# A change to a kernel

A Trainium2 kernel in raw Bass. Each change is traced through the code before it is run; then its result is given, and at the end why.

## The inputs

From the reference program:

~~~python
D_MODEL = 1024
BATCH = 1
SEQ = 256
DEPTH = 2
MIX_A = 512
SGU_GROUPS = 4
SGU_DG = MIX_A // SGU_GROUPS
CHUNK = 128
N_Q_HEADS = 8
N_KV_HEADS = 2
HEAD_DIM = 64
GQ = N_Q_HEADS // N_KV_HEADS
MIX_B = N_Q_HEADS * HEAD_DIM
MIX_WIDTH = MIX_A + MIX_B
WINDOW = 128
BLOCK = 128
N_BUCKETS = 32
MAX_DISTANCE = 128
D_FF = 2816
IN_COLS = 2 * MIX_A + MIX_B + 2 * N_KV_HEADS * HEAD_DIM
EPS = 1e-6
NEG_INF = -1e30
kernel_name = "hybrid_sgu_swa_macaron_encoder"
_drawn_inputs = setup_inputs
def setup_inputs(seed: int = 0) -> dict:
    key = jax.random.key(seed)
    ks = jax.random.split(key, 20)
    f = jnp.float32
    nrm = lambda k, shape, scale: jax.random.normal(k, shape, f) * scale
    gain = lambda k, shape: 1.0 + 0.05 * jax.random.normal(k, shape, f)
    return {
        "x": jax.random.normal(ks[0], (BATCH, SEQ, D_MODEL), f),
        "ffn1_norm": gain(ks[1], (DEPTH, D_MODEL)),
        "ffn1_w_in": nrm(ks[2], (DEPTH, D_MODEL, 2 * D_FF), D_MODEL ** -0.5),
        "ffn1_w_out": nrm(ks[3], (DEPTH, D_FF, D_MODEL), D_FF ** -0.5),
        "mix_norm": gain(ks[4], (DEPTH, D_MODEL)),
        "w_mix_in": nrm(ks[5], (DEPTH, D_MODEL, IN_COLS), D_MODEL ** -0.5),
        "sgu_norm": gain(ks[6], (DEPTH, MIX_A)),
        "sgu_w": nrm(ks[7], (DEPTH, SGU_GROUPS, CHUNK, CHUNK), 0.5 * CHUNK ** -0.5),
        "sgu_b": gain(ks[8], (DEPTH, SGU_GROUPS, CHUNK)),
        "q_norm": gain(ks[9], (DEPTH, HEAD_DIM)),
        "k_norm": gain(ks[10], (DEPTH, HEAD_DIM)),
        "sink": nrm(ks[11], (DEPTH, N_Q_HEADS), 0.5),
        "rel_bias": nrm(ks[12], (N_BUCKETS, N_Q_HEADS), 0.5),
        "w_mix_out": nrm(ks[13], (DEPTH, MIX_WIDTH, D_MODEL), MIX_WIDTH ** -0.5),
        "ffn2_norm": gain(ks[14], (DEPTH, D_MODEL)),
        "ffn2_w_in": nrm(ks[15], (DEPTH, D_MODEL, 2 * D_FF), D_MODEL ** -0.5),
        "ffn2_w_out": nrm(ks[16], (DEPTH, D_FF, D_MODEL), D_FF ** -0.5),
    }
def setup_inputs(seed=0):
    import zlib
    import numpy as np
    out = dict(_drawn_inputs(seed))
    spreads = {}
    factors = {'sgu_norm': 3.929, 'q_norm': 8.0, 'k_norm': 8.0, 'sink': 8.0}
    for name, (base, spread) in spreads.items():
        noise = np.random.default_rng([zlib.crc32(name.encode()), seed]).standard_normal(out[name].shape)
        drawn = base * np.exp(spread * noise) if base else spread * noise
        out[name] = __import__('jax').numpy.asarray(drawn.astype(out[name].dtype))
    for name, factor in factors.items():
        out[name] = (out[name] * factor).astype(out[name].dtype)
    return out
~~~

## The kernel

This version passes the check below. Parts that the changes do not touch are left out, as marked.

~~~python
from contextlib import ExitStack
import numpy as np
import concourse.bass as bass
from concourse import mybir
F32 = mybir.dt.float32
F32R = mybir.dt.float32r
BF16 = mybir.dt.bfloat16
ACT = mybir.ActivationFunctionType
ALU = mybir.AluOpType
AX_X = mybir.AxisListType.X
P = 128
EPS = 1e-6
NEG_INF = -1e30
WINDOW = 128
N_BUCKETS = 32
MAX_DISTANCE = 128
SLOTS = 6
RAW = 3
UNIT = 2048
FC = 256
LAYER_POS = 78
EMPTY = 44
BIAS_AFTER = 10
LAYER_UNITS = LAYER_POS - 1
FFN_BASE = (0, 45)
POS_KV, POS_Q, POS_V, POS_U, POS_OUT = 33, 34, 36, 38, 40
OUT_TILES = (4, 6, 0, 2)
RAW_UNITS = tuple(len([p for p in range(LAYER_POS) if p % RAW == r and p != EMPTY]) for r in range(RAW))
def nth(p):
    return p if p < EMPTY else p - 1
def pos_in(f, c, u):
    return FFN_BASE[f] + (u if c == 0 else 3 * c - 1 + u)
def pos_out(f, c):
    return FFN_BASE[f] + (3 * c + 4 if c < 10 else 32)
def bucket_of(rel):
    nb = N_BUCKETS // 2
    n = np.abs(rel)
    exact = nb // 2
    large = exact + (np.log(np.maximum(n, 1).astype(np.float32) / exact)
                     / np.log(MAX_DISTANCE / exact) * (nb - exact)).astype(np.int32)
    return (rel > 0).astype(np.int32) * nb + np.where(n < exact, n, np.minimum(large, nb - 1))
def by_tokens(v):
    return v.rearrange("p k (i n) -> p k i n", n=32)
def by_channel(v):
    return v.rearrange("p (i k n) -> p k i n", i=4, n=32)
def h_as_loaded(v, kk):
    return v.rearrange("p (i t k n) -> p k t i n", i=4, t=2, k=2)[:, kk, :, :, :]
def h_as_tokens(v):
    return v.rearrange("p (t i n) -> p t i n", t=2, i=4)
def runs_of_buckets():
    rel = np.arange(-WINDOW, WINDOW + 1)
    b = bucket_of(rel)
    cuts = [0] + [i for i in range(1, len(b)) if b[i] != b[i - 1]] + [len(b)]
    return [(int(rel[a]), int(rel[z - 1]) + 1, int(b[a])) for a, z in zip(cuts, cuts[1:])]
FILLS = ["k0", "k1", "q0", "q1", "p0a", "p0b", "p1a", "p1b", "p2a", "p2b", "p3a", "p3b"]
ROW_HALVES = (slice(0, 64), slice(64, 128))
BY_ACT = [n for n in FILLS if not n.endswith("b")]
BY_DVE = [n for n in FILLS if n.endswith("b") or n[0] in "kq"]
PROJ = ["KV", "Q", "V", "U"]
TAKEN = ["KV0", "KV1", "Q0", "Q1", "V0", "V1", "U0", "U1"]
NORMED = ["K0", "K1", "Q0", "Q1", "V0", "V1"]
def encoder(nc, x, ffn1_norm, ffn1_w_in, ffn1_w_out, mix_norm, w_mix_in, sgu_norm, sgu_w, sgu_b,
            q_norm, k_norm, sink, rel_bias, w_mix_out, ffn2_norm, ffn2_w_in, ffn2_w_out, out):
    _, S, D = x.shape
    DEPTH = ffn1_w_in.shape[0]
    DFF = ffn1_w_out.shape[1]
    NCH = DFF // FC
    MIX_A = sgu_norm.shape[1]
    NG = sgu_w.shape[1]
    HD = q_norm.shape[1]
    NH = sink.shape[1]
    KT = D // P
# ... lines 73 to 79 left out
    RELS = 2 * S - 1
    COPIES = 16
    x_rows = nc.dram_tensor("x_rows", (2, P, D // 2), F32, kind="Internal").ap()
    h_rows = nc.dram_tensor("h_rows", (P, 2 * FC), F32, kind="Internal").ap()
    a_rows = nc.dram_tensor("a_rows", (DEPTH, 2, P, MIX_A), F32, kind="Internal").ap()
    bias_rows = nc.dram_tensor("bias_rows", (NH, COPIES, RELS), F32, kind="Internal").ap()
    with ExitStack() as ctx:
        def sb(name, shape, dt=F32):
            return ctx.enter_context(nc.sbuf_tensor(name, shape, dt))
        def bank(name):
            return ctx.enter_context(nc.psum_tensor(name, [P, 512], F32))
        def sem(name):
            return ctx.enter_context(nc.semaphore(name))
# ... lines 93 to 96 left out
        xT = sb("xT", [P, KT, 2, S], F32R)
        xT_hi, xT_lo = xT[:, :, 0, :], xT[:, :, 1, :]
        hT_hi = sb("hT_hi", [P, 2, 2, S], F32R)
        hT_lo = sb("hT_lo", [P, 2, 2, S], F32R)
# ... lines 101 to 105 left out
        sc = sb("sc", [P, 2, 4, S])
        xg, x_turns = [sc[:, i, :, :].rearrange("p (a b) n -> p a (b n)", a=2) for i in range(2)]
        bias = sb("bias", [P, NH, 3 * P])
        qs = sb("qs", [P, 2, MIX_A])
# ... lines 110 to 118 left out
        sq = sb("sq", [P, MIX_A])
# ... lines 120 to 123 left out
        NROW = 60
# ... lines 125 to 127 left out
        G_Q, G_K, G_B = 3 * KT, 3 * KT + 1, 3 * KT + 2
# ... lines 129 to 143 left out
        U = [bank("U0"), bank("U1")]
        TR = [bank("TR0"), bank("TR1")]
        GU = (U, TR)
        acc = [[bank("C0"), bank("C1")], [bank("D0"), bank("D1")]]
        C0, C1 = acc[0]
        PROJ_BANK = {"KV0": U[0], "KV1": U[1], "Q0": C0, "Q1": C1, "V0": U[0], "V1": U[1],
                     "U0": acc[1][0], "U1": U[0]}
        PV, SG = acc[1][1], U[1]
        HT = {0: [C1, acc[1][1]], 10: TR}
        x_loaded = [sem("x_loaded0"), sem("x_loaded1")]
# ... lines 154 to 161 left out
        consts_ready = sem("consts_ready")
        rows_T = sem("rows_T")
        gain_taken = sem("gain_taken")
        first_loaded = [sem("first_loaded0"), sem("first_loaded1")]
# ... lines 166 to 188 left out
        x_back = [sem("x_back0"), sem("x_back1")]
        xg_done = sem("xg_done")
        xT_hi_done = sem("xT_hi_done")
        xT_lo_done = sem("xT_lo_done")
        ms_done = sem("ms_done")
# ... lines 194 to 224 left out
        def n_unit(L, p, j=0):
            return L * LAYER_UNITS + j * 6 + (nth(p) + 1)
        def n_used(L, p, j=0):
            return L * LAYER_UNITS + j * 6 + (SLOTS + nth(p) + 1)
        def n_slot_free(L, p, j=0):
            if p < SLOTS:
                return L * LAYER_UNITS + (p + 1)
            return n_used(L, p - SLOTS if p - SLOTS != EMPTY else p - 2 * SLOTS, j)
        def n_raw_free(L, p, j=0):
            if p < RAW:
                return L * LAYER_UNITS + (p + 1)
            q = p - RAW if p - RAW != EMPTY else p - 2 * RAW
            return L * LAYER_UNITS + j * 6 + (RAW + nth(q) + 1)
        def n_loaded(L, p, j=0):
            k = p // RAW - (1 if p > EMPTY and p % RAW == EMPTY % RAW else 0)
            return L * (32 * RAW_UNITS[p % RAW]) + j * 64 + 32 * (k + 1)
        def n_ffn(L, f, c, t, j=0):
            return L * (4 * NCH) + j * 4 + (2 * NCH * f + 2 * c + t + 1)
        def n_gu(L, f, c, j=0):
            return L * (2 * NCH) + j * 2 + (NCH * f + c + 1)
        def n_turned(L, f, c, j=0):
            return L * (2 * (NCH - 1)) + j * 2 + ((NCH - 1) * f + c)
        def by_trip(L, f, c):
            return c != 10 and (c > 0 or L > 0 or f > 0)
        def n_hT(L, f, c, t):
            return 2 * (2 * L + f) + (2 if c == 10 else 0) + t + 1
        def n_tran(L, q, t, half):
            return L * 12 + (4 * q + 2 * t + half + 1)
        def n_xT_psum(L, q, t, half):
            before = {(0, 0): 0, (0, 1): 4, (0, 2): 8, (0, 3): 10, (1, 1): 12, (1, 2): 16}
            return before[L, q] + 2 * t + half + 1
        def n_trip(L, f):
            return 2 * L + f - 1
        def n_x_new(L, ph, t, half):
            return L * 12 + (4 * (ph + 1) + 2 * t + half + 1)
        def n_inv(L, q, t):
            return L * 6 + (2 * q + t + 1)
        def n_of(L, names, name):
            return L * len(names) + (names.index(name) + 1)
        block = ctx.enter_context(nc.Block())
        @block.sync
        def _(sp):
            def load(L, p, parts, j=0):
                sp.wait_ge(lo_ready, n_raw_free(L, p, j))
                sp.sem_inc(turns_sp, 1)
                dst = raw[:, p % RAW, :]
                for d, s in parts(dst):
                    sp.dma_start(d, s).then_inc(unit_loaded[p % RAW], 16)
            def load_in(L, f, c, u, j=0):
                def parts(dst):
                    d = dst.rearrange("p (k g n) -> p k g n", k=4, g=2)
                    for g in range(2):
                        cols = bass.ds(j * (2 * FC) + (g * DFF + c * FC), FC)
                        yield d[:, :, g, :], w_in[f][bass.ds(L, 1), :, 4 * u:4 * u + 4, cols][0]
                load(L, pos_in(f, c, u), parts, j)
            def load_first(L, u, parts=(0, 1)):
                if 0 in parts:
                    sp.wait_ge(lo_ready, n_raw_free(L, u))
                    sp.sem_inc(turns_sp, 1)
                d = raw[:, u, :].rearrange("p (k g n) -> p k g n", k=4, g=2)
                for part in parts:
                    landed, ks = (first_loaded, unit_loaded)[part][u], slice(2 * part, 2 * part + 2)
                    for g in range(2):
                        sp.dma_start(d[:, ks, g, :], w_in[0][L, :, 4 * u + 2 * part:4 * u + 2 * part + 2,
                                                             g * DFF:g * DFF + FC]).then_inc(landed, 16)
            def load_out(L, f, c, j=0):
                def parts(dst):
                    for kk in range(2):
                        yield (dst[:, kk * D:(kk + 1) * D],
                               w_out[f][bass.ds(L, 1), :, bass.ds(j * 4 + (2 * c + kk), 1), :][0, :, 0, :])
                load(L, pos_out(f, c), parts, j)
            def load_mix(L, p, col, width, k0):
                def parts(dst):
                    n = UNIT // width // 2
                    d = dst.rearrange("p (k n) -> p k n", n=width)
                    for i in range(2):
                        yield (d[:, i * n:(i + 1) * n, :],
                               mix_in[bass.ds(L, 1), :, k0 + i * n:k0 + (i + 1) * n, col:col + width][0])
                load(L, p, parts)
            def load_mix_out(L, i):
                def parts(dst):
                    for kk in range(2):
                        yield dst[:, kk * D:(kk + 1) * D], mix_out[bass.ds(L, 1), :, OUT_TILES[i] + kk, :][0]
                load(L, POS_OUT + i, parts)
            def store_a(L, t):
                sp.wait_ge(a_turned, L * 2 + (t + 1))
                sp.dma_start(a_rows[L, t], qs[:, t, :]).then_inc(a_stored, 16)
            def load_a(L, t):
                sp.wait_ge(a_stored, L * 32 + 16 * (t + 1))
                for j in range(4):
                    src = bass.AP(a_rows.tensor, (2 * L + t) * P * MIX_A + j * P,
                                  [[MIX_A, 32], [32 * MIX_A, 4], [1, P]])
                    sp.dma_start(gv[32 * j:32 * j + 32, t, :].rearrange("p (i n) -> p i n", i=4), src
                                 ).then_inc(a_loaded[t], 16)
            def store_h(L, f, c, j=0):
                sp.wait_ge(h_turned, n_turned(L, f, c, j))
                sp.dma_start(h_rows, h_turns).then_inc(h_stored, 16)
            def load_h(L, f, c, j=0):
                sp.wait_ge(h_stored, 16 * n_turned(L, f, c, j))
                for g in range(4):
                    src = bass.AP(h_rows.tensor, g * P, [[2 * FC, 32], [32 * 2 * FC, 4], [1, P]])
                    sp.dma_start(h_cols[32 * g:32 * g + 32, :].rearrange("p (i n) -> p i n", i=4), src
                                 ).then_inc(h_loaded, 16)
            def trip_of_x(n):
# ... lines 329 to 331 left out
                for half in range(2):
                    sp.wait_ge(x_stored[half], 16 * (n + 1))
                    for g in range(4):
                        src = bass.AP(x_rows.tensor, half * P * 512 + g * P, [[512, 32], [32 * 512, 4], [1, P]])
                        sp.dma_start(xg[32 * g:32 * g + 32, half, :].rearrange("p (i n) -> p i n", i=4), src
                                     ).then_inc(x_back[half], 16)
            def ffn_weights(L, f, after):
                def chunk(c, j=0):
                    load_in(L, f, c + 1, 0, j)
                    load_in(L, f, c + 1, 1, j)
                    if c >= 2:
                        store_h(L, f, c - 1, j)
                        load_h(L, f, c - 1, j)
                    load_out(L, f, c, j)
# ... lines 346 to 398 left out
            def step(ins):
                nonlocal steps
                steps += 1
                ins.then_inc(pool_step, 1)
                pool.wait_ge(pool_step, steps)
# ... lines 404 to 408 left out
            def rsqrt(L, dst, src, tmp, n, width):
                pool.sem_inc(turns_pool, 1)
                step(pool.tensor_scalar(tmp, src, 1.0 / n, EPS, ALU.mult, ALU.add))
                return pool.tensor_tensor(dst, tmp, mhalf[:, 0:width], ALU.pow)
            def inverse_rms(L, q, t):
                pool.wait_ge(ms_done, n_inv(L, q, t))
                rsqrt(L, inv[:, t:t + 1], ms[:, t:t + 1], mean[:, 30 + t:31 + t], D, 1).then_inc(inv_done, 1)
            def norm(L, name, c0, groups, n):
                pool.wait_ge(sums_done, n_of(L, NORMED, name))
                rsqrt(L, rstd[:, c0:c0 + groups], sums[:, c0:c0 + groups], mean[:, c0:c0 + groups], n,
                      groups).then_inc(rstd_done, 1)
# ... lines 420 to 464 left out
        def _(act):
            def split(L, p, j=0):
                act.wait_ge(unit_loaded[p % RAW], n_loaded(L, p, j))
                act.wait_ge(units_used, n_slot_free(L, p, j))
                act.activation(w_hi[:, p % SLOTS, :], raw[:, p % RAW, :], ACT.Copy).then_inc(hi_ready, 1)
            def split_first(L, p):
                act.wait_ge(first_loaded[p], 32 * (L + 1))
                act.wait_ge(units_used, n_slot_free(L, p))
                act.activation(w_hi[:, p, 0:UNIT // 2], raw[:, p, 0:UNIT // 2], ACT.Copy).then_inc(half_hi, 1)
            def split_rest(L, p):
                act.wait_ge(unit_loaded[p], n_loaded(L, p))
                act.activation(w_hi[:, p, UNIT // 2:], raw[:, p, UNIT // 2:], ACT.Copy).then_inc(hi_ready, 1)
# ... lines 477 to 486 left out
            def take_hT(L, f, c, t):
                act.wait_ge(hT_psum, n_hT(L, f, c, t))
                act.activation(hT_hi[:, 0, :, t * P:(t + 1) * P],
                               HT[c][t][:, 0:FC].rearrange("p (k n) -> p k n", k=2), ACT.Copy).then_inc(hT_hi_done, 1)
            def round_h(L, f, c, j=0):
                act.wait_ge(h_loaded, 64 * n_turned(L, f, c, j))
                for kk in range(2):
                    act.activation(h_as_tokens(hT_hi[:, c % 2, kk, :]), h_as_loaded(h_cols, kk), ACT.Copy
                                   ).then_inc(hT_hi_done, 1)
            def sum_squares(L, ph, t):
                if ph < 0:
                    act.wait_ge(x_loaded[t], 16)
                else:
                    act.wait_ge(x_new, n_x_new(L, ph, t, 1))
                if ph >= 0 or t == 1:
                    act.wait_ge(ms_done, n_inv(L, ph + 1, t) - 1)
                act.activation(sq[:, :].bitcast(BF16), xs[:, t, :], ACT.Square, accum_out=ms[:, t:t + 1]).then_inc(ms_done, 1)
            def take_xT_back(L, q):
                for half in range(2):
                    act.wait_ge(xg_done, n_tran(L, q, 1, half))
                    ks = slice(4 * half, 4 * half + 4)
                    act.activation(by_tokens(xT_hi[:, ks, P:2 * P]), by_channel(xg[:, half, :]), ACT.Copy
                                   ).then_inc(xT_hi_done, 1)
            def take_xT(L, q, t, halves=(0, 1)):
                for half in halves:
                    act.wait_ge(xg_done, n_tran(L, q, t, half))
                    act.activation(xT_hi[:, 4 * half:4 * half + 4, t * P:(t + 1) * P],
                                   xg[:, half, :].rearrange("p (k n) -> p k n", k=4), ACT.Copy).then_inc(xT_hi_done, 1)
            def ffn(L, f, after):
                def chunk(c, j=0):
                    split(L, pos_in(f, c + 1, 0), j)
                    if c >= 2:
                        round_h(L, f, c - 1, j)
                    if c != 1:
                        split(L, pos_in(f, c + 1, 1), j)
                    silu(L, f, c, 0, j)
                    silu(L, f, c, 1, j)
                    if c == 1:
                        if by_trip(L, f, 0):
                            round_h(L, f, 0)
                        split(L, pos_in(f, 2, 1))
                    split(L, pos_out(f, c), j)
                split(L, pos_in(f, 1, 0))
                if L == 0 and f == 0:
                    silu(L, f, 0, 0)
                    sum_squares(0, -1, 1)
                    silu(L, f, 0, 1)
                    split(L, pos_in(f, 1, 1))
                    split(L, pos_out(f, 0))
                else:
                    if f == 1:
                        sum_squares(L, 1, 1)
                    else:
                        sum_squares(L - 1, 2, 1)
                    split(L, pos_in(f, 1, 1))
                    silu(L, f, 0, 0)
                    take_xT_back(L, 2 * f)
                    split(L, pos_out(f, 0))
                    silu(L, f, 0, 1)
                if not by_trip(L, f, 0):
                    take_hT(L, f, 0, 0)
                    take_hT(L, f, 0, 1)
                chunk(1)
                with act.Fori(0, 4) as j:
                    chunk(2, j)
                    chunk(3, j)
                split(L, pos_out(f, 10))
                round_h(L, f, 9)
                silu(L, f, 10, 0)
                if after is not None:
                    split(L, after[0])
                elif L < DEPTH - 1:
                    split_first(L + 1, 0)
                    split_rest(L + 1, 0)
                take_hT(L, f, 10, 0)
                if after is not None:
                    split(L, after[1])
                elif L < DEPTH - 1:
                    split_first(L + 1, 1)
                    split_rest(L + 1, 1)
                silu(L, f, 10, 1)
                take_hT(L, f, 10, 1)
                if after is None and L == DEPTH - 1:
                    act.wait_ge(x_new, n_x_new(L, 2, 1, 1) + 1)
                    act.dma_start(out_tiles[1][:, 768:1024], xs[:, 1, 768:1024]).then_inc(stored, 16)
                    return
                sum_squares(L, 2 * f, 0)
                if after is None:
                    if L < DEPTH - 1:
                        take_xT(L, 3, 0)
                else:
                    take_xT(L, 1, 0)
                    split(L, after[2])
                if after is not None:
                    sum_squares(L, 2 * f, 1)
            def take(L, name, dst, func, width):
                t = int(name[-1])
                if t == 0:
                    act.wait_ge(proj_ready, n_of(L, PROJ, name[:-1]))
                else:
                    last = {"KV": POS_KV, "Q": POS_Q + 1, "V": POS_V + 1, "U": POS_U + 1}[name[:-1]]
                    act.wait_ge(units_used, n_used(L, last))
                if name[:-1] == "KV":
                    act.wait_ge(inv_done, n_inv(L, 1, t))
                act.activation(dst, PROJ_BANK[name][:, 0:width], func, scale=inv[:, t:t + 1]).then_inc(proj_taken, 1)
            def take_squares(L, name, n):
                t = int(name[-1])
                if name == "K0":
                    act.wait_ge(ms_done, n_inv(L, 1, 1))
                else:
                    act.wait_ge(sums_done, n_of(L, NORMED, NORMED[NORMED.index(name) - 1]))
                act.activation(sq[:, 0:n], PROJ_BANK[name.replace("K", "KV")][:, 0:n], ACT.Square,
                               scale=inv[:, t:t + 1]).then_inc(sq_done, 1)
            def squares_v(L, t):
                act.wait_ge(sums_done, n_of(L, NORMED, NORMED[NORMED.index(f"V{t}") - 1]))
                act.wait_ge(proj_taken, n_of(L, TAKEN, f"V{t}"))
                act.activation(sq[:, :], gv[:, t, :], ACT.Square).then_inc(sq_done, 1)
            def evacuate(L, name, dst, width=512, scale=1.0):
                n = FILLS.index(name)
                act.wait_ge(tr_filled, n_of(L, FILLS, name))
                src = TR[n % 2][:, 0:width]
                if len(dst.shape) == 3:
                    src = src.rearrange("p (k n) -> p k n", k=dst.shape[1])
                act.activation(dst, src, ACT.Copy, scale=scale).then_inc(tr_act, 1)
            def take_o(L, t):
                act.wait_ge(pv_ready, L * 4 + (2 * t + 2))
                act.activation(xT_hi[:, 4:8, t * P:(t + 1) * P], PV[:, :].rearrange("p (k n) -> p k n", k=4),
                               ACT.Copy).then_inc(o_hi_done, 1)
            def take_a(L, t):
                act.wait_ge(a_loaded[t], (L + 1) * 64)
                act.activation(by_tokens(xT_hi[:, 0:4, t * P:(t + 1) * P]), by_channel(gv[:, t, :]),
                               ACT.Copy).then_inc(a_hi_done, 1)
            def exps(L, r):
                t, half = divmod(r, 2)
                act.wait_ge(scores_biased, L * 4 + (r + 1))
                for i in range(4):
                    c = t * NH + 4 * half + i
                    act.activation(sc[:, r % 2, i, :], sc[:, r % 2, i, :], ACT.Exp, bias=nmx[:, c:c + 1],
                                   accum_out=den[:, c:c + 1])
                c = t * NH + 4 * half
                act.activation(esink[:, c:c + 4], sd[:, c:c + 4], ACT.Exp).then_inc(probs_ready, 1)
            act.dma_start(rows[0:2 * KT, :], ffn1_norm.rearrange("l (k p) -> (l k) p", p=P)).then_inc(gain_loaded, 16)
            take_xT(0, 0, 0, (0,))
            split_first(0, 0)
            take_xT(0, 0, 0, (1,))
            split_rest(0, 0)
            split_first(0, 1)
            sum_squares(0, -1, 0)
            for L in range(DEPTH):
                if L == 0:
                    take_xT(0, 0, 1)
                    split_rest(0, 1)
                ffn(L, 0, [POS_KV, POS_Q, POS_Q + 1])
                take_xT(L, 1, 1)
                take(L, "KV0", kv[:, 0, :], ACT.Copy, 4 * HD)
                take_squares(L, "K0", 2 * HD)
                split(L, POS_V)
                split(L, POS_V + 1)
                take(L, "KV1", kv[:, 1, :], ACT.Copy, 4 * HD)
                take_squares(L, "K1", 2 * HD)
                split(L, POS_U)
                take(L, "Q0", qs[:, 0, :], ACT.Copy, MIX_A)
                take_squares(L, "Q0", MIX_A)
                evacuate(L, "k0", kT_hi[:, :, 0:P], 2 * P, gcur[:, G_K:G_K + 1])
                evacuate(L, "k1", kT_hi[:, :, P:2 * P], 2 * P, gcur[:, G_K:G_K + 1])
                evacuate(L, "q0", qT_hi[:, 0, :, :], 512, gcur[:, G_Q:G_Q + 1])
                take(L, "Q1", qs[:, 1, :], ACT.Copy, MIX_A)
                take_squares(L, "Q1", MIX_A)
                split(L, POS_U + 1)
                exps(L, 0)
                evacuate(L, "q1", qT_hi[:, 1, :, :], 512, gcur[:, G_Q:G_Q + 1])
                take(L, "V0", gv[:, 0, :], ACT.Gelu_apprx_tanh, MIX_A)
                squares_v(L, 0)
                exps(L, 1)
                evacuate(L, "p0a", p_halves[0])
                take(L, "V1", gv[:, 1, :], ACT.Gelu_apprx_tanh, MIX_A)
                squares_v(L, 1)
                exps(L, 2)
                evacuate(L, "p1a", p_halves[0])
                exps(L, 3)
                evacuate(L, "p2a", p_halves[0])
                take_o(L, 0)
                take(L, "U0", qs[:, 0, :], ACT.Gelu_apprx_tanh, MIX_A)
                split(L, POS_OUT)
                evacuate(L, "p3a", p_halves[0])
                split(L, POS_OUT + 1)
                take(L, "U1", qs[:, 1, :], ACT.Gelu_apprx_tanh, MIX_A)
                take_o(L, 1)
                split(L, POS_OUT + 2)
                split(L, POS_OUT + 3)
                take_a(L, 0)
                split(L, FFN_BASE[1])
                take_a(L, 1)
                split(L, FFN_BASE[1] + 1)
                sum_squares(L, 1, 0)
                take_xT(L, 2, 0)
                ffn(L, 1, None)
        @block.vector
        def _(dve):
            steps = 0
            def step(ins):
                nonlocal steps
                steps += 1
                ins.then_inc(dve_step, 1)
                dve.wait_ge(dve_step, steps)
            def split(L, p, j=0):
                dve.wait_ge(hi_ready, n_unit(L, p, j))
                dve.tensor_tensor(w_lo[:, p % SLOTS, :], raw[:, p % RAW, :], w_hi[:, p % SLOTS, :].bitcast(F32),
                                  ALU.subtract).then_inc(lo_ready, 1)
            def split_first(L, p):
                dve.wait_ge(half_hi, L * 2 + (p + 1))
                dve.tensor_tensor(w_lo[:, p, 0:UNIT // 2], raw[:, p, 0:UNIT // 2], w_hi[:, p, 0:UNIT // 2].bitcast(F32),
                                  ALU.subtract).then_inc(half_lo, 1)
            def split_rest(L, p):
                dve.wait_ge(hi_ready, n_unit(L, p))
                dve.tensor_tensor(w_lo[:, p, UNIT // 2:], raw[:, p, UNIT // 2:], w_hi[:, p, UNIT // 2:].bitcast(F32),
                                  ALU.subtract).then_inc(lo_ready, 1)
            def multiply(L, f, c, t, j=0):
                dve.wait_ge(silu_done, n_ffn(L, f, c, t, j))
                up, silu_ = GU[c % 2][t][:, FC:2 * FC], gate[:, t, :]
                if not by_trip(L, f, c):
                    dve.scalar_tensor_tensor(out=h[:, t, :], in0=up, scalar=0.5, in1=silu_, op0=ALU.mult, op1=ALU.mult
                                             ).then_inc(h_done, 1)
                    return
                for kk in range(2):
                    to = h_blocks.rearrange("p (g t k n) -> p t k g n", g=4, t=2, k=2)[:, t, kk, :, :]
                    last = dve.scalar_tensor_tensor(out=to, in0=up[:, kk * P:(kk + 1) * P].rearrange("p (g n) -> p g n", g=4),
                                                    scalar=0.5,
                                                    in1=silu_[:, kk * P:(kk + 1) * P].rearrange("p (g n) -> p g n", g=4),
                                                    op0=ALU.mult, op1=ALU.mult)
                last.then_inc(h_done, 1)
            def turn_h(L, f, c, j=0):
                dve.wait_ge(h_done, n_ffn(L, f, c, 1, j))
                dve.transpose(h_turns, h_blocks).then_inc(h_turned, 1)
            def rest_h(L, f, c, j=0):
                for kk in range(2):
                    dve.wait_ge(hT_hi_done, n_ffn(L, f, c, kk, j))
                    dve.tensor_tensor(h_as_tokens(hT_lo[:, c % 2, kk, :]), h_as_loaded(h_cols, kk),
                                      h_as_tokens(hT_hi[:, c % 2, kk, :]).bitcast(F32), ALU.subtract).then_inc(hT_lo_done, 1)
            def take_hT(L, f, c, t):
                dve.wait_ge(hT_hi_done, n_ffn(L, f, c, t))
                cols = slice(t * P, (t + 1) * P)
                dve.tensor_tensor(hT_lo[:, 0, :, cols], HT[c][t][:, 0:FC].rearrange("p (k n) -> p k n", k=2),
                                  hT_hi[:, 0, :, cols].bitcast(F32), ALU.subtract).then_inc(hT_lo_done, 1)
            def residual(L, ph, t):
                if t == 0:
                    dve.wait_ge(acc_ready, L * 3 + (ph + 1))
                elif ph == 1:
                    dve.wait_ge(units_used, n_used(L, POS_OUT + 3))
                else:
                    if ph == 2 and L == DEPTH - 1:
                        dve.wait_ge(units_used, n_used(L, pos_out(1, 9)))
                        xq = xs[:, 1, 768:1024]
                        dve.scalar_tensor_tensor(out=xq, in0=acc[1][1][:, 256:512], scalar=inv[:, 1:2], in1=xq,
                                                 op0=ALU.mult, op1=ALU.add).then_inc(part_added, 1)
                        dve.wait_ge(part_added, 1)
                    dve.wait_ge(half_sum, L * 2 + (ph // 2 + 1))
                for half in range(2):
# ... lines 745 to 765 left out
            def take_xT_back(L, q):
                g0 = {0: 2 * KT, 2: KT}[q]
                for half in range(2):
                    dve.wait_ge(x_back[half], 64 * (n_trip(L, q // 2) + 1))
                    blocks = xg[:, half, :].rearrange("p (i k n) -> p i k n", i=4, k=4)
                    gain = gcur[:, g0 + 4 * half:g0 + 4 * half + 4].unsqueeze(1).unsqueeze(3).to_broadcast([P, 4, 4, 32])
                    dve.tensor_tensor(blocks, blocks, gain, ALU.mult).then_inc(xg_done, 1)
                for half in range(2):
                    dve.wait_ge(xT_hi_done, n_tran(L, q, 1, half))
                    ks = slice(4 * half, 4 * half + 4)
                    dve.tensor_tensor(by_tokens(xT_lo[:, ks, P:2 * P]), by_channel(xg[:, half, :]),
                                      by_tokens(xT_hi[:, ks, P:2 * P]).bitcast(F32), ALU.subtract).then_inc(xT_lo_done, 1)
            def take_xg(L, q, t, half):
                g0 = {0: 2 * KT, 1: 0, 2: KT, 3: 2 * KT}[q]
                dve.wait_ge(xT_psum, n_xT_psum(L, q, t, half))
                if t == 1:
                    dve.wait_ge(xT_lo_done, n_tran(L, q, 0, half))
                gain = gcur[:, g0 + 4 * half:g0 + 4 * half + 4].unsqueeze(2).to_broadcast([P, 4, P])
                dve.tensor_tensor(xg[:, half, :].rearrange("p (k n) -> p k n", k=4),
                                  TR[half][:, :].rearrange("p (k n) -> p k n", k=4), gain, ALU.mult).then_inc(xg_done, 1)
            def take_xT_lo(L, q, t, half):
                dve.wait_ge(xT_hi_done, n_tran(L, q, t, half))
                ks, cols = slice(4 * half, 4 * half + 4), slice(t * P, (t + 1) * P)
                dve.tensor_tensor(xT_lo[:, ks, cols], xg[:, half, :].rearrange("p (k n) -> p k n", k=4),
                                  xT_hi[:, ks, cols].bitcast(F32), ALU.subtract).then_inc(xT_lo_done, 1)
            def take_xT(L, q, t):
                for half in range(2):
                    take_xg(L, q, t, half)
                for half in range(2):
                    take_xT_lo(L, q, t, half)
            def layer_gains(L):
                for c, src in ((0, 2 * KT), (KT, 4 * KT), (2 * KT, KT)):
                    dve.tensor_copy(gcur[:, c:c + KT], gall[:, bass.ds(L * KT + src, KT)])
                dve.tensor_scalar(gcur[:, G_Q:G_Q + 1], gall[:, bass.ds(L + 48, 1)], float(HD) ** -0.5, None, ALU.mult)
                dve.tensor_copy(gcur[:, G_K:G_K + 1], gall[:, bass.ds(L + 50, 1)])
                step(dve.tensor_copy(gcur[:, G_B:G_B + NG], gall[:, bass.ds(L * NG + 52, NG)]))
            def ffn(L, f, after):
                def chunk(c, j=0):
# ... lines 804 to 806 left out
                    if L == 0 and f == 0 and c == 1:
                        dve.wait_ge(rows_T, 2)
                        step(dve.tensor_copy(gall[:, 2 * KT:NROW], C0[:, 2 * KT:NROW]))
                        dve.sem_inc(gain_taken, 1)
# ... lines 811 to 850 left out
                elif L < DEPTH - 1:
                    split_first(L + 1, 0)
                    split_rest(L + 1, 0)
                take_hT(L, f, 10, 0)
                multiply(L, f, 10, 1)
                if after is not None:
                    split(L, after[1])
                elif L < DEPTH - 1:
                    split_first(L + 1, 1)
                    split_rest(L + 1, 1)
                take_hT(L, f, 10, 1)
                residual(L, 2 * f, 0)
                if after is None:
                    if L < DEPTH - 1:
                        take_xT(L, 3, 0)
                else:
                    take_xT(L, 1, 0)
                residual(L, 2 * f, 1)
                if after is not None:
                    split(L, after[2])
            def sum_of(L, name, c0, groups, n):
                dve.wait_ge(sq_done, n_of(L, NORMED, name))
                dve.tensor_reduce(sums[:, c0:c0 + groups], sq[:, 0:groups * n].rearrange("p (g n) -> p g n", g=groups),
                                  AX_X, ALU.add).then_inc(sums_done, 1)
            def scale_k(L, t):
                dve.wait_ge(rstd_done, n_of(L, NORMED, f"K{t}"))
                for g in range(2):
                    last = dve.tensor_scalar(kd[:, t, g, :].rearrange("p (a d) -> p a d", a=2),
                                             kv[:, t, g * HD:(g + 1) * HD].unsqueeze(1).to_broadcast([P, 2, HD]),
                                             rstd[:, 2 * t + g:2 * t + g + 1], None, ALU.mult)
                last.then_inc(k_normed, 1)
            def scale_q(L, t):
                dve.wait_ge(rstd_done, n_of(L, NORMED, f"Q{t}"))
                qv = qs[:, t, :].rearrange("p (h d) -> p h d", h=NH)
                dve.tensor_tensor(qv, qv, rstd[:, 4 + 8 * t:12 + 8 * t].unsqueeze(2).to_broadcast([P, NH, HD]),
                                  ALU.mult).then_inc(q_normed, 1)
            def scale_v(L, t):
                dve.wait_ge(rstd_done, n_of(L, NORMED, f"V{t}"))
                for g in range(NG):
                    cols = slice(g * P, (g + 1) * P)
                    last = dve.scalar_tensor_tensor(out=gv[:, t, cols], in0=gv[:, t, cols],
                                                    scalar=rstd[:, 20 + 4 * t + g:21 + 4 * t + g],
                                                    in1=sgain[:, cols], op0=ALU.mult, op1=ALU.mult)
                last.then_inc(v_normed, 1)
            def biased(L, r):
                t, half = divmod(r, 2)
                dve.wait_ge(scores_ready, L * 4 + (r + 1))
                dve.sem_inc(turns_dve, 1)
                for i in range(4):
                    hh = 4 * half + i
                    c = t * NH + hh
                    ins = dve.tensor_tensor_reduce(
                        sc[:, r % 2, i, :], acc[0][i % 2][:, (i // 2) * S:(i // 2 + 1) * S],
                        bias[:, hh, (1 - t) * P:(1 - t) * P + S], 1.0, sinks[:, hh:hh + 1],
                        ALU.add, ALU.max, mx[:, c:c + 1])
                step(ins)
                c = t * NH + 4 * half
                dve.tensor_scalar(nmx[:, c:c + 4], mx[:, c:c + 4], -1.0, None, ALU.mult)
                dve.tensor_tensor(sd[:, c:c + 4], sinks[:, 4 * half:4 * half + 4], mx[:, c:c + 4],
                                  ALU.subtract).then_inc(scores_biased, 1)
            def evacuate(L, name, dst):
                n = FILLS.index(name)
                dve.wait_ge(tr_filled, n_of(L, FILLS, name))
                dve.tensor_copy(dst, TR[n % 2][:, :].rearrange("p (k n) -> p k n", k=8)).then_inc(tr_dve, 1)
            def evacuate_lo(L, name, dst, hi, gain):
                n = FILLS.index(name)
                dve.wait_ge(tr_act, n_of(L, BY_ACT, name))
                dve.scalar_tensor_tensor(out=dst, in0=TR[n % 2][:, 0:dst.shape[1] * P].rearrange("p (k n) -> p k n", n=P),
                                         scalar=gain, in1=hi.bitcast(F32), op0=ALU.mult, op1=ALU.subtract
                                         ).then_inc(tr_dve, 1)
            def normalise(L, r):
                t, half = divmod(r, 2)
                c = t * NH + 4 * half
                cs = slice(c, c + 4)
                dve.wait_ge(probs_ready, L * 4 + (r + 1))
                step(dve.tensor_tensor(dtot[:, cs], den[:, cs], esink[:, cs], ALU.add))
                step(dve.reciprocal(rden[:, cs], dtot[:, cs]))
                for i in range(4):
                    last = dve.tensor_scalar(sc[:, r % 2, i, :], sc[:, r % 2, i, :], rden[:, c + i:c + i + 1], None,
                                             ALU.mult)
                last.then_inc(probs_normed, 1)
            def take_o_lo(L, t):
                dve.wait_ge(o_hi_done, L * 2 + (t + 1))
                cols = slice(t * P, (t + 1) * P)
                dve.tensor_tensor(xT_lo[:, 4:8, cols], PV[:, :].rearrange("p (k n) -> p k n", k=4),
                                  xT_hi[:, 4:8, cols].bitcast(F32), ALU.subtract).then_inc(o_lo_done, 1)
            def gated(L, t):
                dve.wait_ge(sg_ready, L * 2 + (t + 1))
                dve.wait_ge(proj_taken, n_of(L, TAKEN, f"U{t}"))
                for g in range(NG):
                    cols = slice(g * P, (g + 1) * P)
                    last = dve.scalar_tensor_tensor(out=gv[:, t, :].rearrange("p (j g n) -> p g j n", j=4, g=NG)[:, g, :, :],
                                                    in0=SG[:, cols].rearrange("p (j n) -> p j n", j=4),
                                                    scalar=gcur[:, G_B + g:G_B + g + 1],
                                                    in1=qs[:, t, cols].rearrange("p (j n) -> p j n", j=4),
                                                    op0=ALU.add, op1=ALU.mult)
                last.then_inc(a_done, 1)
                dve.wait_ge(a_done, L * 2 + (t + 1))
                dve.transpose(qs[:, t, :], gv[:, t, :]).then_inc(a_turned, 1)
            def take_a_lo(L, t):
                dve.wait_ge(a_hi_done, L * 2 + (t + 1))
                cols = slice(t * P, (t + 1) * P)
                dve.tensor_tensor(by_tokens(xT_lo[:, 0:4, cols]), by_channel(gv[:, t, :]),
                                  by_tokens(xT_hi[:, 0:4, cols]).bitcast(F32), ALU.subtract).then_inc(a_lo_done, 1)
            dve.sem_inc(x_new, 4)
            dve.memset(mx[:, :], 0.0).then_inc(units_used, SLOTS)
            dve.sem_inc(lo_ready, RAW)
            dve.wait_ge(rows_T, 1)
            step(dve.tensor_copy(gall[:, 0:2 * KT], C0[:, 0:2 * KT]))
            step(dve.tensor_copy(gcur[:, 2 * KT:3 * KT], gall[:, 0:KT]))
            dve.sem_inc(gain_taken, 1)
            for half in range(2):
                take_xg(0, 0, 0, half)
            take_xT_lo(0, 0, 0, 0)
            split_first(0, 0)
            split_rest(0, 0)
            take_xT_lo(0, 0, 0, 1)
            split_first(0, 1)
            for L in range(DEPTH):
                if L == 0:
                    take_xT(0, 0, 1)
                    split_rest(0, 1)
                ffn(L, 0, [POS_KV, POS_Q, POS_Q + 1])
                take_xT(L, 1, 1)
                sum_of(L, "K0", 0, 2, HD)
                scale_k(L, 0)
                split(L, POS_V)
                sum_of(L, "K1", 2, 2, HD)
                scale_k(L, 1)
                sum_of(L, "Q0", 4, NH, HD)
                evacuate_lo(L, "k0", kT_lo[:, 0, :, :], kT_hi[:, :, 0:P], gcur[:, G_K:G_K + 1])
                scale_q(L, 0)
                evacuate_lo(L, "k1", kT_lo[:, 1, :, :], kT_hi[:, :, P:2 * P], gcur[:, G_K:G_K + 1])
                split(L, POS_V + 1)
                evacuate_lo(L, "q0", qT_lo[:, 0, :, :], qT_hi[:, 0, :, :], gcur[:, G_Q:G_Q + 1])
                sum_of(L, "Q1", 12, NH, HD)
                dve.wait_ge(mix_params, (L + 1) * 96)
                if L > 0:
                    dve.wait_ge(sg_ready, L * 2)
                dve.transpose(wsT[:, :], ws[:, :, :].rearrange("p g q -> p (g q)")).then_inc(ws_turned, 1)
                dve.wait_ge(bias_loaded, 16 * (P // COPIES))
                biased(L, 0)
                scale_q(L, 1)
                split(L, POS_U)
                evacuate_lo(L, "q1", qT_lo[:, 1, :, :], qT_hi[:, 1, :, :], gcur[:, G_Q:G_Q + 1])
                normalise(L, 0)
                biased(L, 1)
                split(L, POS_U + 1)
                evacuate(L, "p0b", p_halves[1])
                normalise(L, 1)
                sum_of(L, "V0", 20, NG, P)
                biased(L, 2)
                scale_v(L, 0)
                evacuate(L, "p1b", p_halves[1])
                biased(L, 3)
                normalise(L, 2)
                sum_of(L, "V1", 24, NG, P)
                normalise(L, 3)
                evacuate(L, "p2b", p_halves[1])
                take_o_lo(L, 0)
                scale_v(L, 1)
                gated(L, 0)
                evacuate(L, "p3b", p_halves[1])
                split(L, POS_OUT)
                split(L, POS_OUT + 1)
                gated(L, 1)
                take_o_lo(L, 1)
                split(L, POS_OUT + 2)
                split(L, POS_OUT + 3)
                take_a_lo(L, 0)
                split(L, FFN_BASE[1])
                take_a_lo(L, 1)
                residual(L, 1, 0)
                split(L, FFN_BASE[1] + 1)
                take_xT(L, 2, 0)
                residual(L, 1, 1)
                ffn(L, 1, None)
        @block.tensor
        def _(pe):
            def split_ready(L, p, j=0):
                pe.wait_ge(lo_ready, L * LAYER_UNITS + j * 6 + (RAW + nth(p) + 1))
            def products(outs, x_hi, x_lo, slot, cols, start, stop, reopened=False):
                for out_, c in zip(outs, cols):
                    pe.matmul(out_, x_hi, w_hi[:, slot, c], start=start, stop=False, skip_group_check=reopened)
                    pe.matmul(out_, x_hi, w_lo[:, slot, c], start=False, stop=False, skip_group_check=reopened)
                for out_, c in zip(outs, cols):
                    last = pe.matmul(out_, x_lo, w_hi[:, slot, c], start=False, stop=stop, skip_group_check=reopened)
                return last
            def project(L, p, t, u, dst, width, j=0, used=1):
                if p < 2:
                    pe.wait_ge(half_lo, L * 2 + (p + 1))
                else:
                    split_ready(L, p, j)
                n = UNIT // width
                for kk in range(n):
                    if p < 2 and kk == n // 2:
                        split_ready(L, p, j)
                    k = n * u + kk
                    last = products([dst], xT_hi[:, k, t * P:(t + 1) * P], xT_lo[:, k, t * P:(t + 1) * P], p % SLOTS,
                                    [slice(kk * width, (kk + 1) * width)], k == 0, k == KT - 1)
                if t == 1 and used > 0:
                    last.then_inc(units_used, used)
                return last
            def sum_out(L, p, t, lhs_hi, lhs_lo, start, stop, j=0, used=1):
                split_ready(L, p, j)
                for kk in range(2):
                    last = products([acc[t][0][:, :], acc[t][1][:, :]], lhs_hi(kk), lhs_lo(kk), p % SLOTS,
                                    [slice(kk * D + n * 512, kk * D + (n + 1) * 512) for n in range(2)],
                                    start and kk == 0, stop and kk == 1)
                if t == 1 and used > 0:
                    last.then_inc(units_used, used)
                return last
            def transpose_x(L, q, t):
                for half in range(2):
                    for i in range(4):
                        k = 4 * half + i
                        last = pe.transpose(TR[half][:, i * P:(i + 1) * P], xs[:, t, k * P:(k + 1) * P], ident[:, :])
                    last.then_inc(xT_psum, 1)
            def enter_first():
                def product(t, k, w_of):
                    kk = k % 4
                    return pe.matmul(U[t][:, :], xT_hi[:, k, t * P:(t + 1) * P], w_of[:, k // 4, kk * 512:(kk + 1) * 512],
                                     start=k == 0 and w_of is w_hi, stop=False)
                def high_high(t, ks):
                    for k in ks:
                        product(t, k, w_hi)
                def high_low(t, ks):
                    for k in ks:
                        last = product(t, k, w_lo)
                    return last
                def low_high(t, ks, stop=False):
                    for k in ks:
                        last = pe.matmul(U[t][:, :], xT_lo[:, k, t * P:(t + 1) * P],
                                         w_hi[:, k // 4, (k % 4) * 512:(k % 4 + 1) * 512],
                                         start=False, stop=stop and k == KT - 1)
                    return last
                pe.wait_ge(half_hi, 1)
                pe.wait_ge(xT_hi_done, n_tran(0, 0, 0, 0))
                high_high(0, (0, 1))
                pe.wait_ge(xT_lo_done, n_tran(0, 0, 0, 0))
                low_high(0, (0, 1))
                pe.wait_ge(half_lo, 1)
# ... lines 1093 to 1098 left out
                pe.wait_ge(x_loaded[1], 16)
                pe.wait_ge(xg_done, n_tran(0, 0, 0, 1))
                transpose_x(0, 0, 1)
                pe.wait_ge(half_hi, 2)
                pe.wait_ge(xT_hi_done, n_tran(0, 0, 0, 1))
                high_high(0, (4, 5))
                pe.wait_ge(xT_lo_done, n_tran(0, 0, 0, 1))
                low_high(0, (4, 5))
                pe.wait_ge(half_lo, 2)
                high_low(0, (4, 5))
                for u in range(2):
                    ks = range(4 * u, 4 * u + 4)
                    pe.wait_ge(xT_hi_done, n_tran(0, 0, 1, u))
                    high_high(1, ks)
                    high_low(1, ks)
                    pe.wait_ge(xT_lo_done, n_tran(0, 0, 1, u))
                    low_high(1, ks, True).then_inc(units_used, 1)
                    if u == 0:
# ... lines 1117 to 1133 left out
            def ffn(L, f):
                def enter(c, t, u, j=0, used=1):
                    last = project(L, pos_in(f, c, u), t, u, GU[c % 2][t][:, :], 2 * FC, j, used)
                    if t == 0 and u == 1:
                        last.then_inc(gu_ready, 1)
                def enter_entry(t, u):
                    pe.wait_ge(xT_lo_done, n_tran(L, 2 * f, t, u))
                    enter(0, t, u)
                def transpose_h(c, t):
                    pe.wait_ge(h_done, n_ffn(L, f, c, t))
                    for kk in range(2):
                        last = pe.transpose(HT[c][t][:, kk * P:(kk + 1) * P], h[:, t, kk * P:(kk + 1) * P], ident[:, :])
                    last.then_inc(hT_psum, 1)
                def leave(c, t, j=0, stop=False, used=1):
                    pe.wait_ge(hT_lo_done, n_ffn(L, f, c, 1 if by_trip(L, f, c) else t, j))
                    cols = slice(t * P, (t + 1) * P)
                    last = sum_out(L, pos_out(f, c), t, lambda kk: hT_hi[:, c % 2, kk, cols],
                                   lambda kk: hT_lo[:, c % 2, kk, cols], c == 0, stop or c == 10, j, used)
                    if t == 0 and c == 10:
                        last.then_inc(acc_ready, 1)
# ... lines 1154 to 1221 left out
            def fill(L, name, blocks):
# ... lines 1223 to 1229 left out
                else:
                    pe.wait_ge(xg_done, n_tran(L, 1, 1, n))
                for i, b in enumerate(blocks):
                    last = pe.transpose(TR[n % 2][:, i * P:(i + 1) * P], b, ident[:, :])
# ... lines 1234 to 1276 left out
            def spatial(L, t):
                if t == 0:
                    pe.wait_ge(ws_turned, L + 1)
                pe.wait_ge(v_normed, L * 2 + (t + 1))
                for g in range(NG):
                    cols = slice(g * P, (g + 1) * P)
                    last = pe.matmul(SG[:, cols], wsT[:, cols], gv[:, t, cols], start=True, stop=True)
                last.then_inc(sg_ready, 1)
            def tiles(v, t):
                return [v[:, t, i * P:(i + 1) * P] for i in range(4)]
            def mix_out_of(L, i, t):
                cols = slice(t * P, (t + 1) * P)
                return sum_out(L, POS_OUT + i, t, lambda kk: xT_hi[:, OUT_TILES[i] + kk, cols],
                               lambda kk: xT_lo[:, OUT_TILES[i] + kk, cols], i == 0, i == 3)
            def warm_up(n, tile):
                for _ in range(n):
                    pe.matmul(C1[:, 0:P], tile, tile, start=True, stop=True)
            def other_rows():
                pe.wait_ge(rows_loaded, 16 * 2)
                pe.wait_ge(head_rows_loaded, 16 * 3)
                pe.wait_ge(gain_taken, 1)
                pe.transpose(C0[:, 0:NROW], rows, ident[0:NROW, 0:NROW]).then_inc(rows_T, 1)
            pe.wait_ge(warm_ready, 1)
            warm_up(5, sq[:, 0:P])
            pe.wait_ge(consts_ready, 1)
            pe.wait_ge(gain_loaded, 16)
            pe.transpose(C0[:, 0:2 * KT], rows[0:2 * KT, :], ident[0:2 * KT, 0:2 * KT]).then_inc(rows_T, 1)
            warm_up(2, ident[:, :])
            pe.wait_ge(x_loaded[0], 16)
            transpose_x(0, 0, 0)
            warm_up(6, ident[:, :])
            for L in range(DEPTH):
                ffn(L, 0)
                pe.wait_ge(xT_lo_done, n_tran(L, 1, 0, 1))
                project(L, POS_KV, 0, 0, U[0][:, 0:4 * HD], 4 * HD).then_inc(proj_ready, 1)
                pe.wait_ge(x_new, n_x_new(L, 0, 1, 1))
                pe.wait_ge(xg_done, n_tran(L, 1, 0, 1))
                transpose_x(L, 1, 1)
                project(L, POS_Q, 0, 0, C0[:, :], MIX_A)
                pe.wait_ge(xT_lo_done, n_tran(L, 1, 1, 1))
                project(L, POS_KV, 1, 0, U[1][:, 0:4 * HD], 4 * HD)
                project(L, POS_Q + 1, 0, 1, C0[:, :], MIX_A).then_inc(proj_ready, 1)
# ... lines 1319 to 1372 left out
_INS = ["x", "ffn1_norm", "ffn1_w_in", "ffn1_w_out", "mix_norm", "w_mix_in", "sgu_norm", "sgu_w", "sgu_b",
        "q_norm", "k_norm", "sink", "rel_bias", "w_mix_out", "ffn2_norm", "ffn2_w_in", "ffn2_w_out"]
def kernel(**inputs):
# ... lines 1376 to 1381 left out
    for name in _INS:
        a = _np.ascontiguousarray(inputs[name])
        arrays[f"in_{name}_dram"] = a
        args.append(nc.dram_tensor(f"in_{name}_dram", a.shape, _mybir.dt.from_np(a.dtype), kind="ExternalInput").ap())
    args.append(nc.dram_tensor("out_0_dram", arrays["in_x_dram"].shape, _mybir.dt.float32, kind="ExternalOutput").ap())
# ... lines 1387 to 1390 left out
~~~

## The check

Each version is built for the chip and then run in the instruction-level simulator with its race detector on. The run must end, and the outputs must be finite and agree with the reference within bounds. A version can fail by a data race, a semaphore race, a deadlock, NaN or inf, wrong values, a read of memory that it has not written, or a refusal by the build. The simulator fills memory that was never written with NaN and refuses most reads of bytes that still belong to an earlier tile.

## Change 1, to the kernel above

~~~diff
--- before.py
+++ after.py
@@ -626,12 +626,12 @@
                 c = t * NH + 4 * half
                 act.activation(esink[:, c:c + 4], sd[:, c:c + 4], ACT.Exp).then_inc(probs_ready, 1)
             act.dma_start(rows[0:2 * KT, :], ffn1_norm.rearrange("l (k p) -> (l k) p", p=P)).then_inc(gain_loaded, 16)
-            take_xT(0, 0, 0, (0,))
             split_first(0, 0)
+            act.wait_ge(rows_T, 1)
+            sum_squares(0, -1, 0)
+            split_rest(0, 0)
             take_xT(0, 0, 0, (1,))
-            split_rest(0, 0)
             split_first(0, 1)
-            sum_squares(0, -1, 0)
             for L in range(DEPTH):
                 if L == 0:
                     take_xT(0, 0, 1)
@@ -959,10 +959,12 @@
             step(dve.tensor_copy(gall[:, 0:2 * KT], C0[:, 0:2 * KT]))
             step(dve.tensor_copy(gcur[:, 2 * KT:3 * KT], gall[:, 0:KT]))
             dve.sem_inc(gain_taken, 1)
-            for half in range(2):
-                take_xg(0, 0, 0, half)
+            take_xg(0, 0, 0, 0)
+            dve.wait_ge(xg_done, n_tran(0, 0, 0, 0))
+            dve.tensor_copy(xT_hi[:, 0:4, 0:P], xg[:, 0, :].rearrange("p (k n) -> p k n", k=4)).then_inc(xT_hi_done, 1)
             take_xT_lo(0, 0, 0, 0)
             split_first(0, 0)
+            take_xg(0, 0, 0, 1)
             split_rest(0, 0)
             take_xT_lo(0, 0, 0, 1)
             split_first(0, 1)
~~~

### Trace

1. Hunks in order.
   - ACT prologue: `take_xT(0, 0, 0, (0,))` is dropped, removing a wait on `xg_done` ≥ 1, a write of `xT_hi[:, 0:4, 0:P]` and one `xT_hi_done` increment. `act.wait_ge(rows_T, 1)` is added. `sum_squares(0, -1, 0)` (`sq`, `ms`, `ms_done`) moves ahead of `split_rest(0, 0)`, which moves ahead of the half-1 take.
   - DVE prologue: the half loop is unrolled. After half 0 come a wait on `xg_done` ≥ 1 and a `tensor_copy` from `xg` to `xT_hi` that increments `xT_hi_done`. `take_xg(0, 0, 0, 1)` (bank TR1, `xg_done`) moves after `split_first(0, 0)`.

2. Counts: `n_tran(0,0,0,half)` is half + 1, so 1 and 2. Before the change ACT raised `xT_hi_done` to 1 and then 2. Now DVE raises it to 1 and ACT's `take_xT(0,0,0,(1,))` to 2. The total is unchanged, so t = 1 still expects 3 and 4.

3. Can ACT's increment come first and satisfy the ≥ 1 waits of PE and DVE? ACT waits `xg_done` ≥ 2. The second `xg_done` increment belongs to `take_xg(0,0,0,1)`, issued after `take_xT_lo(0,0,0,0)`, whose `dve.wait_ge(xT_hi_done, 1)` holds the DVE queue until the copy has finished. The chain is copy, value 1, that wait, `take_xg` half 1, `xg_done` 2, ACT. Only the copy can meet ≥ 1, and value 2 covers both writers.

4. Is the copy's read of `xg` ordered after its write? The write is DVE's own `tensor_tensor` in `take_xg`. The Trainium skill's VectorE page warns that DRAIN does not make a same-engine read-after-write safe without a semaphore. `dve.wait_ge(xg_done, n_tran(0, 0, 0, 0))` waits for that write's completion. `take_xT_lo` then reads `xT_hi` after `xT_hi_done` ≥ 1, again a completion wait.

5. Is the operand legal? The output is `xT_hi[:, 0:4, 0:P]`, [128, 4, 128] F32R in SBUF; the input is `xg[:, 0, :]`, 512 columns viewed as [128, 4, 128] F32. DVE already writes F32R in `xT_lo` and `w_lo`. Any rounding in the copy is recovered by `xT_lo = xg - xT_hi`, computed from the value actually stored. Shapes and dtypes agree.

6. Is the overwrite of `xg` half 0 for t = 1 safe? `take_xg` with t == 1 waits `xT_lo_done` ≥ 1, which follows the copy's completion and the subtraction. ACT no longer reads half 0 for t = 0. For half 1, ACT's read precedes `xT_hi_done` 2, which precedes `xT_lo_done` 2, which the t = 1 take waits on.

7. Does moving `take_xg` half 1 expose TR1? PE fills it before `xT_psum` reaches 2, and DVE waits for 2. PE refills TR in `transpose_x(0, 0, 1)` only after `pe.wait_ge(xg_done, n_tran(0, 0, 0, 1))`, which is 2. That wait covers both bank reads.

8. `sum_squares` writes `sq`, which `warm_up(5, sq[:, 0:P])` reads on PE. Formerly ACT's wait on `xg_done` lay behind `xT_psum`, hence behind the warm-up. Does the new wait replace it? `rows_T` becomes 1 on completion of PE's transpose into C0, issued after those five matmuls. The TensorE page states that matmuls start and end in program order, so the reads are over. Whatever initialised `sq` for `warm_ready` also precedes, through PE's wait. The second `rows_T` increment is PE's own and later.

9. Other inputs of the moved `sum_squares`: `xs[:, 0, :]` is guarded by `x_loaded[0]` ≥ 16. `ms_done` gets its first increment here; the t = 1 call waits ≥ 1 before overwriting `sq`. Pool's `inverse_rms` waits on the same count and may merely start earlier.

10. `split_first(0, 0)` now leads ACT. It needs `first_loaded[0]` ≥ 32 and `units_used` ≥ 1, supplied by DVE's `memset(...).then_inc(units_used, SLOTS)` before any prologue wait. It never depended on the removed take. `half_hi` still goes unit 0 then unit 1.

11. Can the new order cycle?
    - ACT: `half_hi` 1; `rows_T`; `ms_done` 1; `hi_ready` 1; `xg_done` 2; `half_hi` 2.
    - DVE: `xT_psum` 1; copy; lo half 0; `half_hi` 1; `xT_psum` 2; `xg_done` 2; `hi_ready` 1; `xT_hi_done` 2; `half_hi` 2.
    
    ACT's `xg_done` 2 needs only `half_hi` 1 and PE's initial transposes. DVE's `hi_ready` 1 comes before ACT's take. PE's printed waits (`half_hi` 1, `xT_hi_done` 1, `xT_lo_done` 1, `half_lo` 1) need nothing later from PE. Lines 1093 to 1098 of `enter_first` are left out and unread; all printed producers of unit 0's remainder run without PE progress beyond `transpose_x(0, 0, 0)`. No cycle appears.

12. Forecast: a pass. The riskiest new access is `sum_squares` overwriting `sq` near the PE warm-up, closed by `act.wait_ge(rows_T, 1)`; the shared `xT_hi_done` is closed by DVE's ≥ 1 wait ahead of `xg_done` 2. What remains uncertain is the hidden part of `enter_first`.

Verdict before the run: it passes the check (chance of passing: 88 in 100).

### Result

The version passed the check. It also gave the right result on a Trainium2 chip.

## Why change 1 passed

A near version failed with a data race:

~~~text
RaceCondition: Single-core race (core 0)
WRITE(sq) without proper synchronization with prior op READ(sq) which is PE instruction #5, but this WRITE is only synchronized with PE instructions through #0.
Prior Instruction I-3194 :  PE Matmult out=[dt.float32@C1_set:[[512, 128], [1, 128]]] in=[dt.float32@sq_set:[[512, 128], [1, 128]], dt.float32@sq_set:[[512, 128], [1, 128]]] start_tensor_calc=True stop_tensor_calc=True tile_size=(128, 128) tile_position=(0, 0) 
[cut]
~~~

From that version to this one:

~~~diff
--- before.py
+++ after.py
@@ -628,4 +628,5 @@
             act.dma_start(rows[0:2 * KT, :], ffn1_norm.rearrange("l (k p) -> (l k) p", p=P)).then_inc(gain_loaded, 16)
             split_first(0, 0)
+            act.wait_ge(rows_T, 1)
             sum_squares(0, -1, 0)
             split_rest(0, 0)
~~~

The easiest place to break is `sq`. PE reads it in `warm_up(5, sq[:, 0:P])`, and `sum_squares(0, -1, 0)` overwrites it on ACT. Before the change that call came after `take_xT(0, 0, 0, (0,))`. Its `xg_done` wait needs `xT_psum`, which PE raises only after the warm-up. The change moves the call ahead of every such wait on ACT; `x_loaded[0]` and `first_loaded[0]` order nothing against PE.

`act.wait_ge(rows_T, 1)` restores the order. PE raises `rows_T` to 1 at the transpose into C0, issued after the five matmuls, and the Trainium skill's TensorE page states that matmuls start and end in program order.

The near version lacks exactly that line. Its message names a write of `sq` against PE instruction #5, a Matmult with `sq` as both inputs and C1 as output, with the write synchronized only through #0. That is a warm-up matmul, likely the fifth. The checker's rule, from the message, is that the write needs an ordering behind that read.

The other moved part holds too: `take_xT_lo(0, 0, 0, 0)` waits for the copy's `xT_hi_done` before DVE issues `take_xg(0, 0, 0, 1)`, so ACT's increment cannot come first.

The trace in hindsight. The forecast was right. Step 8 decided it: it found the `sq` read in the warm-up, the removed indirect wait, and `rows_T` as its replacement. The near version's message confirms that hazard. Step 3 correctly closed the shared `xT_hi_done` count.



Step 8 took the first writer of `sq` and the source of `warm_ready` from left-out lines. Step 5 took the dtype of `w_lo` the same way. Step 11 left part of `enter_first` open; the completed run settles that no deadlock arises in the simulator, and the correct result on the chip is separate evidence there.

To carry over. When a write is moved earlier on an engine's queue, check which indirect waits it leaves behind, and whether a new wait covers every earlier reader on other engines, including warm-up matmuls that borrow the buffer.
